# A change to a kernel

A Trainium2 kernel in Tile. Each change is traced through the code before it is run; then its result is given, and at the end why.

## The inputs

From the reference program:

~~~python
D_MODEL = 1024
BATCH = 1
SEQ = 512
DEPTH = 1
N_MEM = 256
EPS = 1e-6
MLSTM_HEADS = 4
MLSTM_HEAD_DIM = D_MODEL // MLSTM_HEADS
MLSTM_DIM = MLSTM_HEADS * MLSTM_HEAD_DIM
MLSTM_CHUNK = 128
CONV_WIDTH = 4
SGU_GROUPS = 8
SGU_GROUP_DIM = D_MODEL // SGU_GROUPS
SGU_DIM = SGU_GROUPS * SGU_GROUP_DIM
SGU_CHUNK = 128
N_BRANCH = 2
IN_WIDTHS = (2 * MLSTM_DIM, MLSTM_DIM, MLSTM_DIM, MLSTM_HEADS, MLSTM_HEADS, SGU_DIM, SGU_DIM, N_BRANCH * D_MODEL)
IN_DIM = sum(IN_WIDTHS)
SPLIT_POINTS = tuple(int(s) for s in np.cumsum(IN_WIDTHS)[:-1])
XATTN_HEADS = 4
XATTN_HEAD_DIM = D_MODEL // XATTN_HEADS
XATTN_DIM = XATTN_HEADS * XATTN_HEAD_DIM
MOE_GROUPS = 4
EXPERTS_PER_GROUP = 8
N_EXPERTS = MOE_GROUPS * EXPERTS_PER_GROUP
MOE_TOPK = 2
EXPERT_FF = D_MODEL // 2
MOE_BLOCK = 128
kernel_name = 'hybrid_mlstm_sgu_xattn_hmoe'
~~~

The reference program's inputs, by name, type and shape:

~~~text
x: float32 [1, 512, 1024]
mem: float32 [1, 256, 1024]
norm_mix_g: float32 [1, 1024]
w_in: float32 [1, 1024, 8200]
b_gate: float32 [1, 2048]
b_if: float32 [1, 8]
conv_w: float32 [1, 4, 2048]
conv_b: float32 [1, 2048]
mh_norm_g: float32 [1, 1024]
sgu_norm_g: float32 [1, 1024]
w_s: float32 [1, 8, 128, 128]
b_s: float32 [1, 8, 128]
w_out: float32 [1, 1024, 1024]
norm_x_g: float32 [1, 1024]
norm_mem_g: float32 [1, 1024]
w_xq: float32 [1, 1024, 1024]
w_xkv: float32 [1, 1024, 2048]
w_xo: float32 [1, 1024, 1024]
norm_moe_g: float32 [1, 1024]
w_rg: float32 [1, 1024, 4]
b_rg: float32 [1, 4]
w_re: float32 [1, 1024, 32]
b_re: float32 [1, 32]
w1: float32 [1, 32, 1024, 512]
w3: float32 [1, 32, 1024, 512]
w2: float32 [1, 32, 512, 1024]
norm_f_g: float32 [1024]
~~~

## The kernel

This version passes the check below. Parts that the changes do not touch are left out, as marked.

~~~python
from collections import deque
from contextlib import ExitStack
import numpy as np
import concourse.bass as bass
import concourse.tile as tile
from concourse import mybir
from concourse._compat import with_exitstack
import concourse._compat as _compat
def _warn_once_fixed(msg, *args, **kwargs):
    pass
_compat.warn_once_per_call_stack = _warn_once_fixed
_compat.log.warn_once_per_call_stack = _warn_once_fixed
try:
    import concourse.bass as _b
    _b.log.warn_once_per_call_stack = _warn_once_fixed
except Exception:
    pass
F32 = mybir.dt.float32
F32R = mybir.dt.float32r
BF = mybir.dt.bfloat16
I32 = mybir.dt.int32
AF = mybir.ActivationFunctionType
OP = mybir.AluOpType
AX = mybir.AxisListType
P = 128
D = 1024
S = 512
T = S // P
NMEM = 256
TM = NMEM // P
H = 4
DH = 256
EPS = 1e-6
NE = 32
FF = 512
CAP = 64
BIG = 1e30
SLOT = 2048
NSLOT = 16
NAMES = {}
@with_exitstack
def trunk(ctx: ExitStack, tc: tile.TileContext, a: dict, out: bass.AP, dbg=None):
    nc = tc.nc
    PE, DV, AC, PO = nc.tensor, nc.vector, nc.scalar, nc.gpsimd
    cst = ctx.enter_context(tc.tile_pool(name="cst", bufs=1))
    big = ctx.enter_context(tc.tile_pool(name="big", bufs=1))
    psp = ctx.enter_context(tc.tile_pool(name="psp", bufs=1, space=bass.MemoryType.PSUM))
    ctx.enter_context(tc.manual_schedule())
    def dump(name, ap):
        if dbg is not None and name in dbg:
            nc.sync.dma_start(dbg[name], ap)
    def view(pool, shape, dt, name, tag, bufs, width):
        free = shape[1:]
        NAMES.setdefault(tag, set()).add(name)
        n = int(np.prod(free))
        t = pool.tile([P, n], dt, name=name, tag=tag, bufs=bufs, padded_shape=[P, width])[0:shape[0]]
        if len(free) == 2:
            t = t.rearrange("p (a b) -> p a b", b=free[1])
        elif len(free) == 3:
            t = t.rearrange("p (a b c) -> p a b c", b=free[1], c=free[2])
        return t
    def slot(shape, dt=F32, name="m8"):
        return view(big, shape, dt, name, "m8", NSLOT, SLOT * (2 if dt == BF else 1))
    def k4(shape, dt=F32, name="k4"):
        return view(big, shape, dt, name, "k4", 6, 1028)
    def k2(shape, dt=F32, name="k2"):
        return view(big, shape, dt, name, "k2", 11, (S + 3) * (2 if dt == BF else 1))
    def sm(shape, dt=F32, name="sm"):
        return view(big, shape, dt, name, "sm", 24, 16)
    def md(shape, dt=F32, name="md"):
        return view(big, shape, dt, name, "md", 8, 128)
    def bank(shape, dt=F32, name="ps"):
        return view(psp, shape, dt, name, "ps", 8, 512)
    def rows(w, r0, n, c0, nc_):
        return w[r0:r0 + n, c0:c0 + nc_].rearrange("(k p) c -> p k c", p=P)
    w_in, w_out, w_xq, w_xkv, w_xo = (a[n][0] for n in ("w_in", "w_out", "w_xq", "w_xkv", "w_xo"))
    x_sb = cst.tile([P, T, D], F32, name="x_sb")
    xr = a["x"][0].rearrange("(t p) d -> p t d", p=P)
    def load_x(t):
        nc.sync.dma_start(x_sb[:, t], xr[:, t])
    load_x(0)
    def bcast(v, n, tl):
        nc.gpsimd.dma_start(tl, bass.AP(tensor=v.tensor, offset=v.offset, ap=[[0, P], [1, n]]))
    def gain(name, src, eng=None):
        g = k4([P, D], name=name)
        (eng or nc.gpsimd).dma_start(g, bass.AP(tensor=src.tensor, offset=src.offset, ap=[[0, P], [1, D]]))
        return g
    g_mix = gain("g_mix", a["norm_mix_g"], nc.scalar)
    ident = cst.tile([P, P], F32, name="ident")
    PO.memset(ident, 0.0)
    PO.affine_select(ident, ident, pattern=[[-1, P]], base=0, channel_multiplier=1,
                     compare_op=OP.not_equal, fill=1.0)
    mhalf = cst.tile([P, 16], F32, name="mhalf")
    PO.memset(mhalf, -0.5)
    class Stream:
        def __init__(self, items):
            self.items, self.raw, self.cut = items, {}, {}
        def load(self, i):
            if i < len(self.items) and i not in self.raw:
                w, r0, c0 = self.items[i]
                t = slot([P, 4, 512], name="raw")
                nc.sync.dma_start(t, rows(w, r0, 512, c0, 512))
                self.raw[i] = t
        def split(self, i):
            if i < len(self.items) and i not in self.cut:
                self.load(i)
                raw = self.raw[i]
                hi = slot([P, 4, 512], F32R, name="whi")
                lo = slot([P, 4, 512], F32R, name="wlo")
                for q in range(2):
                    s = slice(2 * q, 2 * q + 2)
                    AC.copy(hi[:, s], raw[:, s])
                    DV.tensor_sub(lo[:, s], raw[:, s], hi[:, s].bitcast(F32))
                self.cut[i] = (hi, lo)
        def at(self, i):
            self.split(i)
            return self.cut[i]
        def ahead(self, i):
            self.split(i + 1)
            self.load(i + 2)
            self.load(i + 3)
    Q0, V0, O0, I0, U0, SV0, G0 = 0, 2048, 3072, 4096, 4104, 5128, 6152
    order = []
    def blk(w, c0):
        order.extend([(w, 0, c0), (w, 512, c0)])
# ... lines 126 to 146 left out
    def nxt():
        r = ws.at(pos[0])
        pos[0] += 1
        return r
    def ahead():
        ws.ahead(pos[0] - 1)
    side = deque()
    def pump(n=1):
        while n > 0 and side:
            try:
                next(side[0])
                n -= 1
            except StopIteration:
                side.popleft()
    def drain():
        pump(10 ** 6)
    def rstd_of(ssq, n, width):
        m = sm([P, n], name="ms")
        DV.tensor_scalar(m, ssq, 1.0 / width, EPS, op0=OP.mult, op1=OP.add)
        r = sm([P, n], name="rs")
        PO.tensor_tensor(r, m, mhalf[:, :n], op=OP.pow)
        return r
    def norm_tok(src, g, dst):
        ssq = sm([P, 1], name="ssq")
        AC.activation(dst, src, AF.Square, accum_out=ssq)
        r = rstd_of(ssq, 1, D)
        DV.scalar_tensor_tensor(dst, src, r, g, op0=OP.mult, op1=OP.mult)
    def transposed(src, hi, lo, t):
        ps = bank([P, 4, P], name="pT")
        for k in range(4):
            PE.transpose(ps[:, k], src[:, k * P:(k + 1) * P], ident)
        ts = slice(t * P, (t + 1) * P)
        AC.copy(hi[:, :, ts], ps)
        DV.tensor_sub(lo[:, :, ts], ps, hi[:, :, ts].bitcast(F32))
    def xparts(n=S):
        return ([slot([P, 4, n], F32R, name=f"xh{i}") for i in range(2)],
                [slot([P, 4, n], F32R, name=f"xl{i}") for i in range(2)])
    def turn(xs, parts, t):
        for i in range(2):
            transposed(xs[:, i * 512:(i + 1) * 512], parts[0][i], parts[1][i], t)
    def norms(n, src, g, parts):
        xs = None
        for t in range(n + 1):
            new = None
            if t < n:
                new = k4([P, D], name="xs")
                norm_tok(src(t), g, new)
            if xs is not None:
                turn(xs, parts, t - 1)
            xs = new
            yield
    def three(ps, lh, ll, rh, rl, first, last):
        PE.matmul(ps, lh, rh, start=first, stop=False)
        PE.matmul(ps, ll, rh, start=False, stop=False)
        PE.matmul(ps, lh, rl, start=False, stop=last)
    def tok_unit(ps, parts, kh, w, t, first, last):
        hi, lo = w
        ts = slice(t * P, (t + 1) * P)
        for k in range(4):
            three(ps, parts[0][kh][:, k, ts], parts[1][kh][:, k, ts], hi[:, k], lo[:, k],
                  first and k == 0, last and k == 3)
    def block_tok(parts, evac, nt=T, pre=None, pumps=1):
        ps = {}
        for kh in range(2):
# ... lines 211 to 213 left out
            for t in range(nt):
# ... lines 215 to 223 left out
                pump(pumps)
    def block_T(parts, evac, pumps=1):
        ps = {}
        for kh in range(2):
# ... lines 228 to 249 left out
    def norm0(t):
        x0[t] = k4([P, D], name="xs")
        norm_tok(x_sb[:, t], g_mix, x0[t])
    norm0(0)
    ws.split(0)
    vrow = md([88, P], name="vrow")
    nc.scalar.dma_start(vrow[0:64], a["conv_w"][0].rearrange("j (c p) -> (j c) p", p=P))
    nc.scalar.dma_start(vrow[64:80], a["conv_b"][0].rearrange("(c p) -> c p", p=P))
    nc.scalar.dma_start(vrow[80:88], a["b_s"][0])
    vec = cst.tile([P, 88], F32, name="vec")
    wif = cst.tile([P, 8, 8], F32, name="wif")
    nc.scalar.dma_start(wif, w_in[:, I0:I0 + 8].rearrange("(k p) c -> p k c", p=P))
    bif = cst.tile([64, 1], F32, name="bif")
# ... lines 263 to 267 left out
    PO.affine_select(maskbig, maskbig, pattern=[[1, P]], base=0, channel_multiplier=-1,
                     compare_op=OP.is_ge, fill=BIG)
    sel = k2([4, 4, P], name="sel")
    PO.memset(sel, 1.0)
    PO.affine_select(sel, sel, pattern=[[-1, 4], [0, P]], base=0, channel_multiplier=1,
                     compare_op=OP.is_equal, fill=0.0)
    ones_r = md([4, P], name="ones_r")
    PO.memset(ones_r, 1.0)
    def pre0(t):
        if t + 1 < T:
            norm0(t + 1)
        turn(x0[t], xn, t)
# ... lines 280 to 284 left out
    def v_block(hb):
        for hh in range(2):
            vt[2 * hb + hh] = k4([P, T, DH + 1], name="v")
            PO.memset(vt[2 * hb + hh][:, :, DH:DH + 1], 1.0)
        def evac(t, ps):
            for hh in range(2):
                AC.copy(vt[2 * hb + hh][:, t, 0:DH], ps[:, hh * DH:(hh + 1) * DH])
        block_tok(xn, evac, pre=pre0 if hb == 0 else None)
# ... lines 293 to 295 left out
        def evac(m, ps):
            cb = which * 8 + hb * 4 + m
            xp = k2([P, S + 3], name="xp")
            PO.memset(xp[:, 0:3], 0.0)
            AC.copy(xp[:, 3:], ps)
            acc = k2([P, S], name="cacc")
            AC.activation(acc, ps, AF.Identity, bias=vec[:, 64 + cb:65 + cb],
                          scale=vec[:, 48 + cb:49 + cb])
            for j in (2, 1, 0):
                DV.scalar_tensor_tensor(acc, xp[:, j:j + S], vec[:, j * 16 + cb:j * 16 + cb + 1],
                                        acc, op0=OP.mult, op1=OP.add)
            AC.activation(dst[:, m], acc, AF.Silu)
        block_T(xn, evac)
    def if_block():
# ... lines 310 to 317 left out
        ps = bank([P, S], name="pif")
# ... lines 319 to 329 left out
        AC.activation(e, e, AF.Exp, scale=-1.0)
        AC.activation(e, e, AF.Ln, bias=1.0)
        DV.scalar_tensor_tensor(f, f, 0.0, e, op0=OP.min, op1=OP.subtract)
# ... lines 333 to 362 left out
        for n, kk in enumerate(sorted(srcs)):
# ... lines 364 to 366 left out
        cols = cst.tile([P, 14, 4], F32, name="cols")
# ... lines 368 to 376 left out
        for hh in range(2):
# ... lines 378 to 417 left out
    def o_block(hb):
        og[hb] = slot([P, T, 512], name="og")
        def evac(t, ps):
            AC.activation(og[hb][:, t], ps, AF.Sigmoid)
        block_tok(xn, evac)
    def gate_evac(c0, use):
        bg = k2([P, 512], name="bg")
        bcast(a["b_gate"][0, c0:c0 + 512], 512, bg)
        def evac(t, ps):
            z = k2([P, 512], name="gz")
            DV.tensor_tensor(z, ps, bg, op=OP.add)
            AC.activation(z, z, AF.Sigmoid)
            use(t, z)
        return evac
    sgw = {}
    def sgu_prep():
        wsn = slot([P, 8, P], name="wsn")
        nc.gpsimd.dma_start(wsn, a["w_s"][0].rearrange("g t s -> t g s"))
        PO.affine_select(wsn, wsn, pattern=[[0, 8], [-1, P]], base=0, channel_multiplier=1,
                         compare_op=OP.is_ge, fill=0.0)
        sgw["t"] = slot([P, 8, P], name="wsT")
        for _ in range(4):
            yield
        for i in range(2):
            ps = bank([P, 4, P], name="pws")
            for k in range(4):
                PE.transpose(ps[:, k], wsn[:, 4 * i + k], ident)
            AC.copy(sgw["t"][:, 4 * i:4 * i + 4], ps)
            yield
    for hb in range(2):
        if hb == 1:
            side.append(sgu_prep())
        v_block(hb)
        if hb == 0:
            pv_ = bank([P, 88], name="pvec")
            PE.transpose(pv_, vrow, ident[0:88, 0:88])
            AC.copy(vec, pv_)
            g_mh = gain("g_mh", a["mh_norm_g"])
            side.append(if_block())
        qk_block(hb, 0)
        qk_block(hb, 1)
# ... lines 459 to 461 left out
        def use(t, z, hb=hb):
            DV.tensor_mul(og[hb][:, t], og[hb][:, t], z)
# ... lines 464 to 469 left out
    svq = cst.tile([P, 2, T], F32, name="svq")
    def sv_block(hb):
        sv[hb] = slot([P, T, 512], name="sv")
        def evac(t, ps):
            AC.activation(sv[hb][:, t], ps, AF.Gelu_apprx_tanh)
            sq = k2([P, 512], name="sq")
            AC.activation(sq, sv[hb][:, t], AF.Square, accum_out=svq[:, hb, t:t + 1])
        block_tok(xn, evac)
# ... lines 478 to 489 left out
    def u_block(hb):
        ub[hb] = slot([P, T, 512], name="ub")
        def evac(t, ps):
            AC.activation(ub[hb][:, t], ps, AF.Gelu_apprx_tanh)
        block_tok(xn, evac)
    def mix(hb):
        for gl in range(4):
            g = hb * 4 + gl
            gs = slice(gl * P, (gl + 1) * P)
            ps = bank([P, T, P], name="mixp")
            PE.matmul(ps, sgw["t"][:, g], sv[hb][:, :, gs], start=True, stop=True)
            DV.scalar_tensor_tensor(ub[hb][:, :, gs], ps, vec[:, 80 + g:81 + g], ub[hb][:, :, gs],
                                    op0=OP.add, op1=OP.mult)
            yield
# ... lines 504 to 506 left out
        def use(t, z, hb=hb):
            DV.tensor_mul(z, z, ub[hb][:, t])
            DV.tensor_add(ya[hb][:, t], ya[hb][:, t], z)
        block_tok(xn, gate_evac(D + hb * 512, use))
        drain()
    yT = xparts()
    def half_tok(parts, kh, c, pumps=1):
        w = nxt()
        ahead()
        for t in range(T):
            ps = bank([P, 512], name="acc")
            tok_unit(ps, parts, kh, w, t, True, True)
            xs = x_sb[:, t, c * 512:(c + 1) * 512]
            DV.tensor_add(xs, xs, ps)
            pump(pumps)
# ... lines 522 to 525 left out
    def side_y1():
        for t in range(T):
            transposed(ya[1][:, t], yT[0][1], yT[1][1], t)
            yield
# ... lines 530 to 532 left out
    def mem_src(t):
        return mem_sb[t]
# ... lines 535 to 547 left out
    wt = {}
    def half_load(w, r0, nr, name):
        k = nr // P
        t = slot([P, k, 2048 // k], name=name)
        nc.sync.dma_start(t, w(r0, nr))
        return t
    def block_loads(tag, e):
        def of(w):
            if isinstance(e, int):
                return lambda r0, n: w[e, r0:r0 + n].rearrange("(k p) c -> p k c", p=P)
            return lambda r0, n: w[bass.ds(e, 1), r0:r0 + n].rearrange("o (k p) c -> p (o k) c", p=P)
        r = []
        for kh in range(2):
            for n, w in (("1", w1), ("3", w3)):
                r.append(((tag, n, kh), lambda w=w, kh=kh, n=n: half_load(of(w), kh * 512, 512, "we" + n)))
        for kh in range(2):
            r.append(((tag, "2", kh), lambda kh=kh: half_load(of(w2), kh * 256, 256, "we2")))
        return r
    todo = deque()
    for e in range(NE):
        todo.extend(block_loads(e, e))
    dyn = [False]
    def moe_load(n):
        for _ in range(n):
            if not todo and not dyn[0]:
                dyn[0] = True
                todo.extend(block_loads(NE, ov))
            if todo:
                k, f = todo.popleft()
                wt[k] = f()
    kt = slot([P, 8, NMEM], name="kt")
    vm = slot([P, TM, D], name="vm")
    xq_in = xparts()
    def later(f):
        yield
        f()
        yield
    side.append(norms(T, lambda t: x_sb[:, t], g_x, xq_in))
    for c in range(4):
        def evac(t, ps, c=c):
            if c >= 2:
                AC.copy(vm[:, t, (c - 2) * 512:(c - 1) * 512], ps)
                return
            kr = k2([P, 512], name="kr")
            AC.copy(kr, ps)
            def turn_k():
                pt = bank([P, 4, P], name="pT")
                for k in range(4):
                    PE.transpose(pt[:, k], kr[:, k * P:(k + 1) * P], ident)
                DV.tensor_copy(kt[:, 4 * c:4 * c + 4, t * P:(t + 1) * P], pt)
            side.append(later(turn_k))
# ... lines 599 to 601 left out
    oT = xparts()
# ... lines 603 to 625 left out
        def turn_p(hh, tp):
            if tp == 0:
                pTs[hh] = k4([P, TM, S], name="pT_sb")
            pr = prs[hh, tp]
            pt = bank([P, TM, 2, P], name="pT")
            for m in range(TM):
                for tt in range(2):
                    PE.transpose(pt[:, m, tt], pr[:, tt, m * P:(m + 1) * P], ident)
            AC.copy(pTs[hh][:, :, tp * 256:(tp + 1) * 256], pt.rearrange("p m a b -> p m (a b)"))
        def pv(hh, eb):
            h = 2 * hb + hh
            ps = bank([P, S], name="po")
            for m in range(TM):
                PE.matmul(ps, vm[:, m, h * DH + eb * P:h * DH + (eb + 1) * P], pTs[hh][:, m],
                          start=m == 0, stop=m == TM - 1)
            kk = 2 * hh + eb
            AC.copy(oT[0][hb][:, kk], ps)
            DV.tensor_sub(oT[1][hb][:, kk], ps, oT[0][hb][:, kk].bitcast(F32))
        for f, hh, i in ((score, 0, 0), (score, 0, 1), (score, 1, 0), (turn_p, 0, 0), (score, 1, 1),
                         (turn_p, 0, 1), (turn_p, 1, 0), (pv, 0, 0), (turn_p, 1, 1), (pv, 0, 1),
                         (pv, 1, 0), (pv, 1, 1)):
            f(hh, i)
            yield
    for hb in range(2):
        qx[hb] = slot([P, 4, S], name="qx")
        def evac(m, ps, hb=hb):
            AC.copy(qx[hb][:, m], ps)
        block_T(xq_in, evac, pumps=2)
        drain()
        side.append(attn(hb))
    half_tok(oT, 0, 0, pumps=2)
    half_tok(oT, 0, 1, pumps=2)
    drain()
    moe_load(5)
    half_tok(oT, 1, 0)
    moe_load(NSLOT - 12)
    g_moe = gain("g_moe", a["norm_moe_g"])
    wr = cst.tile([P, 8, 36], F32, name="wr")
    nc.gpsimd.dma_start(wr[:, :, 0:4], a["w_rg"][0].rearrange("(k p) c -> p k c", p=P))
    nc.gpsimd.dma_start(wr[:, :, 4:36], a["w_re"][0].rearrange("(k p) c -> p k c", p=P))
    br = cst.tile([P, 36], F32, name="br")
    bcast(a["b_rg"][0], 4, br[:, 0:4])
    bcast(a["b_re"][0], 32, br[:, 4:36])
    io8 = cst.tile([P, 8], F32, name="io8")
    PO.iota(io8, pattern=[[1, 8]], base=-8, channel_multiplier=0, allow_small_or_imprecise_dtypes=True)
    io64 = cst.tile([P, CAP], F32, name="io64")
    PO.iota(io64, pattern=[[1, CAP]], base=0, channel_multiplier=0, allow_small_or_imprecise_dtypes=True)
    io7 = cst.tile([P, 7], F32, name="io7")
    PO.iota(io7, pattern=[[CAP, 7]], base=CAP, channel_multiplier=0, allow_small_or_imprecise_dtypes=True)
    tri = cst.tile([P, P], BF, name="tri")
    PO.memset(tri, 1.0)
    PO.affine_select(tri, tri, pattern=[[1, P]], base=0, channel_multiplier=-1, compare_op=OP.is_gt, fill=0.0)
    identb = cst.tile([P, P], BF, name="identb")
    AC.copy(identb, ident)
    onesb = cst.tile([P, P], BF, name="onesb")
    PO.memset(onesb, 1.0)
    lg = cst.tile([P, T, 36], F32, name="lg")
    x3 = [slot([P, T, D], BF, name=f"x3{i}") for i in range(3)]
    xm, xmT = {}, {}
    def r_norm(t):
        xm[t] = k4([P, D], name="xs")
        norm_tok(x_sb[:, t], g_moe, xm[t])
    def r_turn(t):
        xmT[t] = k4([P, 8, P], name="xT")
        for i in range(2):
            ps = bank([P, 4, P], name="pT")
            for k in range(4):
                PE.transpose(ps[:, k], xm[t][:, (4 * i + k) * P:(4 * i + k + 1) * P], ident)
            if i == 0 or t < T - 1:
                AC.copy(xmT[t][:, 4 * i:4 * i + 4], ps)
            else:
                DV.tensor_copy(xmT[t][:, 4:8], ps)
    def r_logits(t):
        pl = bank([P, 36], name="pl")
        for k in range(8):
            PE.matmul(pl, xmT[t][:, k], wr[:, k], start=k == 0, stop=k == 7)
        DV.tensor_tensor(lg[:, t], pl, br, op=OP.add)
    def r_parts(t):
        AC.copy(x3[0][:, t], xm[t])
        PO.tensor_tensor(xm[t], xm[t], x3[0][:, t], op=OP.subtract)
        AC.copy(x3[1][:, t], xm[t])
        PO.tensor_tensor(x3[2][:, t], xm[t], x3[1][:, t], op=OP.subtract)
    def routing():
        for t in range(T):
            r_norm(t)
            if t >= 1:
                r_turn(t - 1)
            if t >= 2:
                r_logits(t - 2)
            if t == 2:
                r_parts(0)
            yield
    side.append(routing())
    half_tok(oT, 1, 1)
    drain()
    r_parts(1)
    r_logits(T - 2)
    r_turn(T - 1)
    r_logits(T - 1)
    moe_load(4)
    dump("x2", x_sb)
    dump("lg", lg)
    r_parts(2)
    def b2(ap, shape):
        return ap.to_broadcast(shape)
    def first_max(v, n, nm):
        m = sm([P, T, 1], name="mx" + nm)
        DV.tensor_reduce(m, v, axis=AX.X, op=OP.max)
        eq = md([P, T, n], name="eq" + nm)
        DV.tensor_tensor(eq, v, b2(m, [P, T, n]), op=OP.is_equal)
        io = io8[:, None, 0:n].to_broadcast([P, T, n])
        DV.tensor_tensor(eq, eq, io, op=OP.mult)
        ix = sm([P, T, 1], name="ix" + nm)
        DV.tensor_reduce(ix, eq, axis=AX.X, op=OP.min)
        oh = md([P, T, n], name="oh" + nm)
        DV.tensor_tensor(oh, io, b2(ix, [P, T, n]), op=OP.is_equal)
        return m, oh
# ... lines 743 to 745 left out
    DV.tensor_tensor(em, el.rearrange("p t (g e) -> p t g e", g=4),
                     goh[:, :, :, None].to_broadcast([P, T, 4, 8]), op=OP.mult)
    eg = md([P, T, 8], name="eg")
    DV.tensor_reduce(eg, em.rearrange("p t g e -> p t e g"), axis=AX.X, op=OP.add)
    m1, oh1 = first_max(eg, 8, "1")
    r_parts(T - 1)
    eg2 = md([P, T, 8], name="eg2")
    DV.scalar_tensor_tensor(eg2, oh1, -3e38, eg, op0=OP.mult, op1=OP.add)
    m2, oh2 = first_max(eg2, 8, "2")
    def spread(dst, src):
        DV.tensor_tensor(dst.rearrange("p t (g e) -> p t g e", g=4),
                         goh[:, :, :, None].to_broadcast([P, T, 4, 8]),
                         src[:, :, None, :].to_broadcast([P, T, 4, 8]), op=OP.mult)
    ch = md([P, T, 8], name="ch")
    DV.tensor_add(ch, oh1, oh2)
    A = cst.tile([P, T, NE], BF, name="A")
# ... lines 762 to 769 left out
    posm = cst.tile([P, T, NE], F32, name="posm")
    DV.tensor_tensor(posm, pp[:, 0:T], off_, op=OP.add)
    dump("posm", posm)
    def gating():
        ge = md([P, T, 4], name="gexp")
        DV.tensor_tensor(ge, gl, b2(gm, [P, T, 4]), op=OP.subtract)
        AC.activation(ge, ge, AF.Exp)
        gs = sm([P, T, 1], name="gsum")
        DV.tensor_reduce(gs, ge, axis=AX.X, op=OP.add)
        dd = sm([P, T, 1], name="dd")
        DV.tensor_sub(dd, m2, m1)
        AC.activation(dd, dd, AF.Exp)
        den = sm([P, T, 1], name="den")
        DV.scalar_tensor_tensor(den, dd, 1.0, gs, op0=OP.add, op1=OP.mult)
        g1 = sm([P, T, 1], name="g1")
        DV.reciprocal(g1, den)
        g2 = sm([P, T, 1], name="g2")
        DV.tensor_mul(g2, g1, dd)
        gt8 = md([P, T, 8], name="gt8")
        DV.tensor_tensor(gt8, oh1, b2(g1, [P, T, 8]), op=OP.mult)
        gt8b = md([P, T, 8], name="gt8b")
        DV.tensor_tensor(gt8b, oh2, b2(g2, [P, T, 8]), op=OP.mult)
        DV.tensor_add(gt8, gt8, gt8b)
        gate = md([P, T, NE], name="gate")
        spread(gate, gt8)
        for i in range(3):
            DV.tensor_copy(g3[:, :, :, i], gate)
            if i < 2:
                DV.tensor_sub(gate, gate, g3[:, :, :, i])
        nx = k2([P, NE, 7], name="nx")
        cnt = md([P, NE], name="cntf")
        DV.tensor_copy(cnt, pp[:, T])
        DV.tensor_tensor(nx, cnt[:, :, None].to_broadcast([P, NE, 7]),
                         io7[:, None, :].to_broadcast([P, NE, 7]), op=OP.is_gt)
        nxr = md([P, NE], name="nxr")
        DV.tensor_reduce(nxr, nx, axis=AX.X, op=OP.add)
        one = md([P, NE], name="one")
        PO.memset(one, 1.0)
        DV.tensor_tensor_scan(cume, one, nxr, 0.0, op0=OP.mult, op1=OP.add)
    g3 = cst.tile([P, T, NE, 3], BF, name="g3")
    cume = cst.tile([P, NE], F32, name="cume")
    io32 = cst.tile([P, NE], F32, name="io32")
    PO.iota(io32, pattern=[[1, NE]], base=0, channel_multiplier=0, allow_small_or_imprecise_dtypes=True)
    def over(j, name):
        le = md([P, NE], name="le")
        DV.tensor_scalar(le, cume, j, None, op0=OP.is_le)
        ej = sm([P, 1], name="ej")
        DV.tensor_reduce(ej, le, axis=AX.X, op=OP.add)
        DV.tensor_tensor(le, le, cume, op=OP.mult)
        b = sm([P, 1], name="bj")
        DV.tensor_reduce(b, le, axis=AX.X, op=OP.max)
        DV.tensor_sub(b, b, j)
        DV.tensor_scalar(b, b, float(CAP), -float(CAP), op0=OP.mult, op1=OP.add)
        oe = md([P, NE], name="oe")
        DV.tensor_scalar(oe, io32, ej, None, op0=OP.is_equal)
        ei = cst.tile([P, 1], I32, name="ei" + name)
        DV.tensor_scalar(ei, ej, float(NE - 1), None, op0=OP.min)
        pr = md([P, T, NE], name="opr")
        DV.tensor_tensor(pr, posm, oe[:, None, :].to_broadcast([P, T, NE]), op=OP.mult)
        cur = cst.tile([P, T, 1], F32, name="cur" + name)
        DV.tensor_reduce(cur, pr, axis=AX.X, op=OP.add)
        DV.tensor_scalar(cur, cur, b, None, op0=OP.add)
        gg = cst.tile([P, T, 1, 3], BF, name="gov" + name)
        gp = k2([P, T, 3, NE], name="gp")
        for t in range(T):
            DV.tensor_tensor(gp[:, t], g3[:, t].rearrange("p e q -> p q e"),
                             oe[:, None, :].to_broadcast([P, 3, NE]), op=OP.mult)
        with nc.allow_low_precision("one of the summands is not zero"):
            DV.tensor_reduce(gg[:, :, 0], gp, axis=AX.X, op=OP.add)
        return ei, cur, gg
    def onehot(n, ps_):
        oh = k2([P, T, n, CAP], BF, name="oh")
        for t in range(T):
            DV.tensor_tensor(oh[:, t], io64[:, None, :].to_broadcast([P, n, CAP]),
                             ps_[:, t, :, None].to_broadcast([P, n, CAP]), op=OP.is_equal)
        return oh
    def gather(oh, n, xg, i):
        ps = bank([P, 4, n * CAP], name="pg")
        for k in range(4):
            kk = 4 * i + k
            for t in range(T):
                for q in range(3):
                    PE.matmul(ps[:, k], x3[q][:, t, kk * P:(kk + 1) * P],
                              oh[:, t].rearrange("p n c -> p (n c)"),
                              start=t == 0 and q == 0, stop=t == T - 1 and q == 2)
        if i == 0:
            AC.copy(xg[:, 0:4], ps)
        else:
            DV.tensor_copy(xg[:, 4:8], ps)
    def gates_of(oh, gs_):
        n = len(gs_)
        pg = bank([P, n, 3], name="pgate")
        for i, g in enumerate(gs_):
            for t in range(T):
                PE.matmul(pg[64:128, i], oh[:, t, i], g(t), start=t == 0, stop=t == T - 1)
        gc = sm([P, n], name="gc")
        DV.tensor_reduce(gc[64:128], pg[64:128], axis=AX.X, op=OP.add)
        return gc
    def slots_T(oh, n):
        pt = bank([P, T, P], BF, name="pOT")
        for t in range(T):
            PE.transpose(pt[0:n * CAP, t], oh[:, t].rearrange("p n c -> p (n c)"), identb)
        oT_ = k2([P, T, P], F32R, name="ohT")
        AC.copy(oT_[0:n * CAP], pt[0:n * CAP])
        return oT_
    def up(w, xg, par):
        ps = bank([P, FF], name="h13")
        xs_ = slice(par * CAP, (par + 1) * CAP)
        for k in range(8):
            for i, n in enumerate("13"):
                PE.matmul(ps[i * 64:(i + 1) * 64], xg[:, k, xs_], w[n, k // 4][:, k % 4],
                          start=k == 0, stop=k == 7)
        return ps
    def act(ps, gc):
        si = k2([P, FF], name="si")
        AC.activation(si[64:128], ps[0:64], AF.Silu)
        hh = k2([P, FF], name="hh")
        DV.scalar_tensor_tensor(hh[64:128], ps[64:128], gc, si[64:128], op0=OP.mult, op1=OP.mult)
        return hh
    def turn_h(hh):
        pt = bank([P, 4, 64], name="phT")
        for f in range(4):
            PE.transpose(pt[:, f], hh[64:128, f * P:(f + 1) * P], ident[64:128, 64:128])
        hT = k2([P, 4, 64], name="hT")
        AC.copy(hT, pt)
        return hT
    def down(w, hT):
        po = bank([P, 512], name="po")
        for f in range(4):
            for dh in range(2):
                PE.matmul(po[dh * 64:(dh + 1) * 64], hT[:, f], w["2", f // 2][:, f % 2, dh * 512:(dh + 1) * 512],
                          start=f == 0, stop=f == 3)
        return po
    def parts(po, o_h, o_l, par):
        for dh in range(2):
            d_, s_ = slice(par * 64, par * 64 + 64), slice(dh * 64, dh * 64 + 64)
            cs = slice(dh * 512, (dh + 1) * 512)
            AC.copy(o_h[d_, cs], po[s_])
            DV.tensor_sub(o_l[d_, cs], po[s_], o_h[d_, cs].bitcast(F32))
    def combine(oT_, o_h, o_l, n, ts=range(T)):
        r = slice(0, n * CAP)
        for t in ts:
            for dh in range(2):
                cs = slice(dh * 512, (dh + 1) * 512)
                ps = bank([P, 512], name="pc")
                PE.matmul(ps, oT_[r, t], o_h[r, cs], start=True, stop=False)
                PE.matmul(ps, oT_[r, t], o_l[r, cs], start=False, stop=True)
                DV.tensor_add(x_sb[:, t, cs], x_sb[:, t, cs], ps)
    def of_expert(e):
        return {k[1:]: v for k, v in wt.items() if k[0] == e}
    oh = onehot(2, posm[:, :, 0:2])
    xg = k4([P, 8, 2 * CAP], name="xg")
    gather(oh, 2, xg, 0)
    gather(oh, 2, xg, 1)
    gating()
    jz = sm([P, 1], name="jz")
    PO.memset(jz, 0.0)
    ei, ocur, ogate = over(jz, "0")
    ov = nc.values_load(ei[0:1, 0:1], engines=[mybir.EngineType.SP], min_val=0, max_val=NE - 1)
    gc = None
    late = None
    NB = NE // 2
    for p in range(NB + 1):
        n = 2 if p < NB else 1
        nn = 2 if p + 1 < NB else 1
        for par in range(n):
            e = 2 * p + par
            w = of_expert(e)
            ps = up(w, xg, par)
            moe_load(4)
            if gc is None:
                gc = gates_of(oh, [lambda t, e=e: g3[:, t, e] for e in (0, 1)])
            hh = act(ps, gc[64:128, par:par + 1])
            if par == 0:
                if late:
                    combine(*late, ts=(0, 1))
                hT = turn_h(hh)
                oT_ = slots_T(oh, n)
                if late:
                    combine(*late, ts=(2, 3))
                    late = None
                if p < NB:
                    ohn = onehot(nn, posm[:, :, e + 2:e + 4] if nn == 2 else ocur)
            else:
                xgn = k4([P, 8, nn * CAP], name="xg")
                gather(ohn, nn, xgn, 0)
                hT = turn_h(hh)
                gcn = gates_of(ohn, [lambda t, f=f: g3[:, t, f] for f in (e + 1, e + 2)] if nn == 2
                               else [lambda t: ogate[:, t, 0]])
                gather(ohn, nn, xgn, 1)
            po = down(w, hT)
            moe_load(2)
            if par == 0:
                o_h = k4([P, D], F32R, name="o_h")
                o_l = k4([P, D], F32R, name="o_l")
            parts(po, o_h, o_l, par)
        late = (oT_, o_h, o_l, n)
        if p < NB:
            oh, xg, gc = ohn, xgn, gcn
        if p == NB - 1:
            g_f = gain("g_f", a["norm_f_g"])
    combine(*late)
    total = cst.tile([P, 1], I32, name="total")
    DV.tensor_scalar(total, cume[:, NE - 1:NE], -1.0, 0.0, op0=OP.add, op1=OP.max)
    more = nc.values_load(total[0:1, 0:1], min_val=0, max_val=NE)
    jt = cst.tile([P, 1], F32, name="jt")
    PO.memset(jt, 0.0)
    with tc.For_i(0, more):
        DV.tensor_scalar(jt, jt, 1.0, None, op0=OP.add)
        ei1, cur1, gov1 = over(jt, "1")
        ov1 = nc.values_load(ei1[0:1, 0:1], engines=[mybir.EngineType.SP], min_val=0, max_val=NE - 1)
        w = {k[1:]: f() for k, f in block_loads("x", ov1)}
        oh1_ = onehot(1, cur1)
        xg1 = k4([P, 8, CAP], name="xg")
        gather(oh1_, 1, xg1, 0)
        gather(oh1_, 1, xg1, 1)
        gc1 = gates_of(oh1_, [lambda t: gov1[:, t, 0]])
        o_h = k4([P, D], F32R, name="o_h")
        o_l = k4([P, D], F32R, name="o_l")
        oT1 = slots_T(oh1_, 1)
        po = down(w, turn_h(act(up(w, xg1, 0), gc1[64:128, 0:1])))
        parts(po, o_h, o_l, 0)
        combine(oT1, o_h, o_l, 1)
    dump("x3", x_sb)
    of = out[0].rearrange("(t p) d -> p t d", p=P)
    for t in range(T):
        y = k4([P, D], name="yo")
        norm_tok(x_sb[:, t], g_f, y)
        nc.sync.dma_start(of[:, t], y)
_INS = ['x', 'mem', 'norm_mix_g', 'w_in', 'b_gate', 'b_if', 'conv_w', 'conv_b', 'mh_norm_g', 'sgu_norm_g',
        'w_s', 'b_s', 'w_out', 'norm_x_g', 'norm_mem_g', 'w_xq', 'w_xkv', 'w_xo', 'norm_moe_g', 'w_rg', 'b_rg',
        'w_re', 'b_re', 'w1', 'w3', 'w2', 'norm_f_g']
def kernel(**inputs):
# ... lines 1003 to 1006 left out
    for name in _INS:
        v = np.ascontiguousarray(inputs[name])
        arrays[f"in_{name}"] = v
        args[name] = nc.dram_tensor(f"in_{name}", v.shape, mybir.dt.from_np(v.dtype), kind="ExternalInput").ap()
    o = nc.dram_tensor("out_0", (1, S, D), F32, kind="ExternalOutput").ap()
# ... lines 1012 to 1016 left out
~~~

## The check

Each version is built for the chip and then run in the instruction-level simulator with its race detector on. The run must end, and the outputs must be finite and agree with the reference within bounds. A version can fail by a data race, a semaphore race, a deadlock, NaN or inf, wrong values, a read of memory that it has not written, or a refusal by the build. The simulator fills memory that was never written with NaN and refuses most reads of bytes that still belong to an earlier tile. Tile gives a tile its slot at its first write; tiles of one tag take their slots in the order in which the code first writes them, while other ready work may be reordered; a deadlock over slots is found when the kernel is built. The race detector takes semaphore waits and drains, with what follows from them, as order. Queue order serves between TensorE's matmuls and transposes, except in the row-tile case below; on another engine it does not order a compute instruction's write after an earlier compute instruction's read, whatever the distance. It also counts as data races, when nothing orders them, two engines on one PSUM bank and 32-partition quadrant, reads included; two matmuls from different row tiles of one tiling mode into one bank and quadrant; and two Pool instructions in which different Q7 cores both read or both write the same 16 partitions, the cores being counted from each operand's start partition. A wait on an engine's compute instruction covers its earlier compute instructions. Most reads of SBUF or PSUM bytes last written under another tensor's name are refused, padding included.

## Change 1, to the kernel above

~~~diff
--- before.py
+++ after.py
@@ -37,6 +37,7 @@
 BIG = 1e30
 SLOT = 2048
 NSLOT = 16
+LATE = 1
 NAMES = {}
 @with_exitstack
 def trunk(ctx: ExitStack, tc: tile.TileContext, a: dict, out: bass.AP, dbg=None):
@@ -252,11 +253,12 @@
         norm_tok(x_sb[:, t], g_mix, x0[t])
     norm0(0)
     ws.split(0)
-    vrow = md([88, P], name="vrow")
+    vrow = md([96, P], name="vrow")
     nc.scalar.dma_start(vrow[0:64], a["conv_w"][0].rearrange("j (c p) -> (j c) p", p=P))
     nc.scalar.dma_start(vrow[64:80], a["conv_b"][0].rearrange("(c p) -> c p", p=P))
     nc.scalar.dma_start(vrow[80:88], a["b_s"][0])
-    vec = cst.tile([P, 88], F32, name="vec")
+    nc.scalar.dma_start(vrow[88:96], a["norm_moe_g"][0].rearrange("(c p) -> c p", p=P))
+    vec = cst.tile([P, 96], F32, name="vec")
     wif = cst.tile([P, 8, 8], F32, name="wif")
     nc.scalar.dma_start(wif, w_in[:, I0:I0 + 8].rearrange("(k p) c -> p k c", p=P))
     bif = cst.tile([64, 1], F32, name="bif")
@@ -449,8 +451,8 @@
             side.append(sgu_prep())
         v_block(hb)
         if hb == 0:
-            pv_ = bank([P, 88], name="pvec")
-            PE.transpose(pv_, vrow, ident[0:88, 0:88])
+            pv_ = bank([P, 96], name="pvec")
+            PE.transpose(pv_, vrow, ident[0:96, 0:96])
             AC.copy(vec, pv_)
             g_mh = gain("g_mh", a["mh_norm_g"])
             side.append(if_block())
@@ -566,15 +568,10 @@
     todo = deque()
     for e in range(NE):
         todo.extend(block_loads(e, e))
-    dyn = [False]
     def moe_load(n):
-        for _ in range(n):
-            if not todo and not dyn[0]:
-                dyn[0] = True
-                todo.extend(block_loads(NE, ov))
-            if todo:
-                k, f = todo.popleft()
-                wt[k] = f()
+        for _ in range(min(n, len(todo))):
+            k, f = todo.popleft()
+            wt[k] = f()
     kt = slot([P, 8, NMEM], name="kt")
     vm = slot([P, TM, D], name="vm")
     xq_in = xparts()
@@ -657,9 +654,6 @@
     half_tok(oT, 0, 1, pumps=2)
     drain()
     moe_load(5)
-    half_tok(oT, 1, 0)
-    moe_load(NSLOT - 12)
-    g_moe = gain("g_moe", a["norm_moe_g"])
     wr = cst.tile([P, 8, 36], F32, name="wr")
     nc.gpsimd.dma_start(wr[:, :, 0:4], a["w_rg"][0].rearrange("(k p) c -> p k c", p=P))
     nc.gpsimd.dma_start(wr[:, :, 4:36], a["w_re"][0].rearrange("(k p) c -> p k c", p=P))
@@ -672,6 +666,8 @@
     PO.iota(io64, pattern=[[1, CAP]], base=0, channel_multiplier=0, allow_small_or_imprecise_dtypes=True)
     io7 = cst.tile([P, 7], F32, name="io7")
     PO.iota(io7, pattern=[[CAP, 7]], base=CAP, channel_multiplier=0, allow_small_or_imprecise_dtypes=True)
+    io32 = cst.tile([P, NE], F32, name="io32")
+    PO.iota(io32, pattern=[[1, NE]], base=0, channel_multiplier=0, allow_small_or_imprecise_dtypes=True)
     tri = cst.tile([P, P], BF, name="tri")
     PO.memset(tri, 1.0)
     PO.affine_select(tri, tri, pattern=[[1, P]], base=0, channel_multiplier=-1, compare_op=OP.is_gt, fill=0.0)
@@ -679,53 +675,62 @@
     AC.copy(identb, ident)
     onesb = cst.tile([P, P], BF, name="onesb")
     PO.memset(onesb, 1.0)
+    g_col = vec[:, 88:96]
+    DV.tensor_tensor(wr, wr, g_col[:, :, None].to_broadcast([P, 8, 36]), op=OP.mult)
     lg = cst.tile([P, T, 36], F32, name="lg")
-    x3 = [slot([P, T, D], BF, name=f"x3{i}") for i in range(3)]
-    xm, xmT = {}, {}
-    def r_norm(t):
-        xm[t] = k4([P, D], name="xs")
-        norm_tok(x_sb[:, t], g_moe, xm[t])
-    def r_turn(t):
-        xmT[t] = k4([P, 8, P], name="xT")
-        for i in range(2):
-            ps = bank([P, 4, P], name="pT")
-            for k in range(4):
-                PE.transpose(ps[:, k], xm[t][:, (4 * i + k) * P:(4 * i + k + 1) * P], ident)
-            if i == 0 or t < T - 1:
-                AC.copy(xmT[t][:, 4 * i:4 * i + 4], ps)
-            else:
-                DV.tensor_copy(xmT[t][:, 4:8], ps)
+    ssq2 = cst.tile([P, T, 2], F32, name="ssq2")
+    x3 = []
+    xT, rr, xd = {}, {}, {}
+    def r_half(t, i):
+        ps = bank([P, 4, P], name="pT")
+        for k in range(4):
+            PE.transpose(ps[:, k], x_sb[:, t, (4 * i + k) * P:(4 * i + k + 1) * P], ident)
+        sq = k2([P, 512], name="sq")
+        AC.activation(sq, x_sb[:, t, i * 512:(i + 1) * 512], AF.Square, accum_out=ssq2[:, t, i:i + 1])
+        xT[t, i] = k2([P, 4, P], name="xT")
+        AC.copy(xT[t, i], ps)
+        if i == 1:
+            sq_ = sm([P, 1], name="sq2")
+            DV.tensor_add(sq_, ssq2[:, t, 0:1], ssq2[:, t, 1:2])
+            rr[t] = rstd_of(sq_, 1, D)
     def r_logits(t):
         pl = bank([P, 36], name="pl")
         for k in range(8):
-            PE.matmul(pl, xmT[t][:, k], wr[:, k], start=k == 0, stop=k == 7)
-        DV.tensor_tensor(lg[:, t], pl, br, op=OP.add)
-    def r_parts(t):
-        AC.copy(x3[0][:, t], xm[t])
-        PO.tensor_tensor(xm[t], xm[t], x3[0][:, t], op=OP.subtract)
-        AC.copy(x3[1][:, t], xm[t])
-        PO.tensor_tensor(x3[2][:, t], xm[t], x3[1][:, t], op=OP.subtract)
-    def routing():
+            PE.matmul(pl, xT[t, k // 4][:, k % 4], wr[:, k], start=k == 0, stop=k == 7)
+        DV.scalar_tensor_tensor(lg[:, t], pl, rr[t], br, op0=OP.mult, op1=OP.add)
+    def r_parts0(t):
+        AC.activation(x3[0][:, t], x_sb[:, t], AF.Copy, scale=rr[t])
+        xd[t] = k4([P, D], name="xd")
+        if t < T - 1:
+            DV.scalar_tensor_tensor(xd[t], x_sb[:, t], rr[t], x3[0][:, t], op0=OP.mult, op1=OP.subtract)
+        else:
+            AC.activation(xd[t], x_sb[:, t], AF.Copy, scale=rr[t])
+            PO.tensor_tensor(xd[t], xd[t], x3[0][:, t], op=OP.subtract)
+    def r_parts1(t):
+        AC.copy(x3[1][:, t], xd[t])
+        PO.tensor_tensor(x3[2][:, t], xd[t], x3[1][:, t], op=OP.subtract)
+    def routing(i):
+        yield
         for t in range(T):
-            r_norm(t)
-            if t >= 1:
-                r_turn(t - 1)
-            if t >= 2:
-                r_logits(t - 2)
-            if t == 2:
-                r_parts(0)
+            r_half(t, i)
+            if i == 1 and t >= 1:
+                r_logits(t - 1)
+                r_parts0(t - 1)
+                r_parts1(t - 1)
             yield
-    side.append(routing())
+    side.append(routing(0))
+    half_tok(oT, 1, 0)
+    moe_load(NSLOT - 12)
+    x3.extend(slot([P, T, D], BF, name=f"x3{i}") for i in range(3))
+    side.append(routing(1))
     half_tok(oT, 1, 1)
     drain()
-    r_parts(1)
-    r_logits(T - 2)
-    r_turn(T - 1)
     r_logits(T - 1)
+    r_parts0(T - 1)
+    r_parts1(T - 1)
     moe_load(4)
     dump("x2", x_sb)
     dump("lg", lg)
-    r_parts(2)
     def b2(ap, shape):
         return ap.to_broadcast(shape)
     def first_max(v, n, nm):
@@ -748,7 +753,6 @@
     eg = md([P, T, 8], name="eg")
     DV.tensor_reduce(eg, em.rearrange("p t g e -> p t e g"), axis=AX.X, op=OP.add)
     m1, oh1 = first_max(eg, 8, "1")
-    r_parts(T - 1)
     eg2 = md([P, T, 8], name="eg2")
     DV.scalar_tensor_tensor(eg2, oh1, -3e38, eg, op0=OP.mult, op1=OP.add)
     m2, oh2 = first_max(eg2, 8, "2")
@@ -803,13 +807,16 @@
                          io7[:, None, :].to_broadcast([P, NE, 7]), op=OP.is_gt)
         nxr = md([P, NE], name="nxr")
         DV.tensor_reduce(nxr, nx, axis=AX.X, op=OP.add)
+        DV.tensor_copy(flag, nxr)
         one = md([P, NE], name="one")
-        PO.memset(one, 1.0)
+        DV.tensor_scalar(one, io32, float(LATE), None, op0=OP.is_ge)
+        DV.tensor_sub(nxr, nxr, one)
+        DV.tensor_scalar(nxr, nxr, 0.0, None, op0=OP.max)
+        DV.memset(one, 1.0)
         DV.tensor_tensor_scan(cume, one, nxr, 0.0, op0=OP.mult, op1=OP.add)
     g3 = cst.tile([P, T, NE, 3], BF, name="g3")
     cume = cst.tile([P, NE], F32, name="cume")
-    io32 = cst.tile([P, NE], F32, name="io32")
-    PO.iota(io32, pattern=[[1, NE]], base=0, channel_multiplier=0, allow_small_or_imprecise_dtypes=True)
+    flag = cst.tile([P, NE], I32, name="flag")
     def over(j, name):
         le = md([P, NE], name="le")
         DV.tensor_scalar(le, cume, j, None, op0=OP.is_le)
@@ -820,6 +827,9 @@
         DV.tensor_reduce(b, le, axis=AX.X, op=OP.max)
         DV.tensor_sub(b, b, j)
         DV.tensor_scalar(b, b, float(CAP), -float(CAP), op0=OP.mult, op1=OP.add)
+        lt = sm([P, 1], name="lt")
+        DV.tensor_scalar(lt, ej, float(LATE), -float(CAP), op0=OP.is_ge, op1=OP.mult)
+        DV.tensor_add(b, b, lt)
         oe = md([P, NE], name="oe")
         DV.tensor_scalar(oe, io32, ej, None, op0=OP.is_equal)
         ei = cst.tile([P, 1], I32, name="ei" + name)
@@ -837,25 +847,20 @@
         with nc.allow_low_precision("one of the summands is not zero"):
             DV.tensor_reduce(gg[:, :, 0], gp, axis=AX.X, op=OP.add)
         return ei, cur, gg
-    def onehot(n, ps_):
-        oh = k2([P, T, n, CAP], BF, name="oh")
-        for t in range(T):
-            DV.tensor_tensor(oh[:, t], io64[:, None, :].to_broadcast([P, n, CAP]),
-                             ps_[:, t, :, None].to_broadcast([P, n, CAP]), op=OP.is_equal)
-        return oh
-    def gather(oh, n, xg, i):
+    def onehot(oh, i, ps_):
+        DV.tensor_tensor(oh[:, :, i], io64[:, None, :].to_broadcast([P, T, CAP]),
+                         ps_.to_broadcast([P, T, CAP]), op=OP.is_equal)
+    def gather(oh, i, n, xg, h):
         ps = bank([P, 4, n * CAP], name="pg")
         for k in range(4):
-            kk = 4 * i + k
+            kk = 4 * h + k
             for t in range(T):
                 for q in range(3):
                     PE.matmul(ps[:, k], x3[q][:, t, kk * P:(kk + 1) * P],
-                              oh[:, t].rearrange("p n c -> p (n c)"),
+                              oh[:, t, i:i + n].rearrange("p n c -> p (n c)"),
                               start=t == 0 and q == 0, stop=t == T - 1 and q == 2)
-        if i == 0:
-            AC.copy(xg[:, 0:4], ps)
-        else:
-            DV.tensor_copy(xg[:, 4:8], ps)
+        DV.tensor_tensor(xg[:, 4 * h:4 * h + 4, i * CAP:(i + n) * CAP], ps,
+                         g_col[:, 4 * h:4 * h + 4, None].to_broadcast([P, 4, n * CAP]), op=OP.mult)
     def gates_of(oh, gs_):
         n = len(gs_)
         pg = bank([P, n, 3], name="pgate")
@@ -872,13 +877,15 @@
         oT_ = k2([P, T, P], F32R, name="ohT")
         AC.copy(oT_[0:n * CAP], pt[0:n * CAP])
         return oT_
-    def up(w, xg, par):
+    def up(w, xg, par, loads=0):
         ps = bank([P, FF], name="h13")
         xs_ = slice(par * CAP, (par + 1) * CAP)
         for k in range(8):
             for i, n in enumerate("13"):
                 PE.matmul(ps[i * 64:(i + 1) * 64], xg[:, k, xs_], w[n, k // 4][:, k % 4],
                           start=k == 0, stop=k == 7)
+            if k % 4 == 3:
+                moe_load(loads)
         return ps
     def act(ps, gc):
         si = k2([P, FF], name="si")
@@ -903,93 +910,107 @@
     def parts(po, o_h, o_l, par):
         for dh in range(2):
             d_, s_ = slice(par * 64, par * 64 + 64), slice(dh * 64, dh * 64 + 64)
-            cs = slice(dh * 512, (dh + 1) * 512)
-            AC.copy(o_h[d_, cs], po[s_])
-            DV.tensor_sub(o_l[d_, cs], po[s_], o_h[d_, cs].bitcast(F32))
+            AC.copy(o_h[dh][d_], po[s_])
+            DV.tensor_sub(o_l[dh][d_], po[s_], o_h[dh][d_].bitcast(F32))
     def combine(oT_, o_h, o_l, n, ts=range(T)):
         r = slice(0, n * CAP)
         for t in ts:
             for dh in range(2):
                 cs = slice(dh * 512, (dh + 1) * 512)
                 ps = bank([P, 512], name="pc")
-                PE.matmul(ps, oT_[r, t], o_h[r, cs], start=True, stop=False)
-                PE.matmul(ps, oT_[r, t], o_l[r, cs], start=False, stop=True)
+                PE.matmul(ps, oT_[r, t], o_h[dh][r], start=True, stop=False)
+                PE.matmul(ps, oT_[r, t], o_l[dh][r], start=False, stop=True)
                 DV.tensor_add(x_sb[:, t, cs], x_sb[:, t, cs], ps)
+    def halves(f, name):
+        t = f([P, 2, 512], F32R, name=name)
+        return [t[:, 0], t[:, 1]]
+    def block(w, pos_, gate_):
+        oh = k2([P, T, 1, CAP], BF, name="oh")
+        onehot(oh, 0, pos_)
+        xg = k2([P, 8, CAP], name="xg1")
+        for h in range(2):
+            gather(oh, 0, 1, xg, h)
+        gc = gates_of(oh, [gate_])
+        oT_ = slots_T(oh, 1)
+        po = down(w, turn_h(act(up(w, xg, 0), gc[64:128, 0:1])))
+        o_h = [k2([P, 512], F32R, name="o_h") for _ in range(2)]
+        o_l = [k2([P, 512], F32R, name="o_l") for _ in range(2)]
+        parts(po, o_h, o_l, 0)
+        combine(oT_, o_h, o_l, 1)
     def of_expert(e):
         return {k[1:]: v for k, v in wt.items() if k[0] == e}
-    oh = onehot(2, posm[:, :, 0:2])
+    oh = k2([P, T, 2, CAP], BF, name="oh")
+    onehot(oh, 0, posm[:, :, 0:1])
     xg = k4([P, 8, 2 * CAP], name="xg")
-    gather(oh, 2, xg, 0)
-    gather(oh, 2, xg, 1)
+    for h in range(2):
+        gather(oh, 0, 1, xg, h)
+    onehot(oh, 1, posm[:, :, 1:2])
     gating()
-    jz = sm([P, 1], name="jz")
-    PO.memset(jz, 0.0)
-    ei, ocur, ogate = over(jz, "0")
-    ov = nc.values_load(ei[0:1, 0:1], engines=[mybir.EngineType.SP], min_val=0, max_val=NE - 1)
     gc = None
     late = None
     NB = NE // 2
-    for p in range(NB + 1):
-        n = 2 if p < NB else 1
-        nn = 2 if p + 1 < NB else 1
-        for par in range(n):
+    for p in range(NB):
+        for par in range(2):
             e = 2 * p + par
             w = of_expert(e)
-            ps = up(w, xg, par)
-            moe_load(4)
+            ps = up(w, xg, par, 2 if e < LATE else 0)
             if gc is None:
                 gc = gates_of(oh, [lambda t, e=e: g3[:, t, e] for e in (0, 1)])
+                for h in range(2):
+                    gather(oh, 1, 1, xg, h)
             hh = act(ps, gc[64:128, par:par + 1])
             if par == 0:
                 if late:
                     combine(*late, ts=(0, 1))
                 hT = turn_h(hh)
-                oT_ = slots_T(oh, n)
+                oT_ = slots_T(oh, 2)
                 if late:
                     combine(*late, ts=(2, 3))
                     late = None
-                if p < NB:
-                    ohn = onehot(nn, posm[:, :, e + 2:e + 4] if nn == 2 else ocur)
+                if p + 1 < NB:
+                    ohn = k2([P, T, 2, CAP], BF, name="oh")
+                    for i in range(2):
+                        onehot(ohn, i, posm[:, :, e + 2 + i:e + 3 + i])
+            elif p + 1 < NB:
+                xgn = k4([P, 8, 2 * CAP], name="xg")
+                gather(ohn, 0, 2, xgn, 0)
+                hT = turn_h(hh)
+                gcn = gates_of(ohn, [lambda t, f=f: g3[:, t, f] for f in (e + 1, e + 2)])
+                gather(ohn, 0, 2, xgn, 1)
             else:
-                xgn = k4([P, 8, nn * CAP], name="xg")
-                gather(ohn, nn, xgn, 0)
                 hT = turn_h(hh)
-                gcn = gates_of(ohn, [lambda t, f=f: g3[:, t, f] for f in (e + 1, e + 2)] if nn == 2
-                               else [lambda t: ogate[:, t, 0]])
-                gather(ohn, nn, xgn, 1)
             po = down(w, hT)
-            moe_load(2)
             if par == 0:
-                o_h = k4([P, D], F32R, name="o_h")
-                o_l = k4([P, D], F32R, name="o_l")
+                o_h = halves(k4, "o_h")
+                o_l = halves(k4, "o_l")
             parts(po, o_h, o_l, par)
-        late = (oT_, o_h, o_l, n)
-        if p < NB:
+            if e < LATE:
+                moe_load(2)
+                continue
+            if e == NE - 1:
+                combine(oT_, o_h, o_l, 2)
+            again = nc.values_load(flag[0:1, e:e + 1], min_val=0, max_val=7)
+            with tc.If(again > 0):
+                pos2 = sm([P, T, 1], name="pos2")
+                DV.tensor_scalar(pos2, posm[:, :, e:e + 1], -float(CAP), None, op0=OP.add)
+                block(w, pos2, lambda t, e=e: g3[:, t, e])
+            moe_load(6)
+        late = (oT_, o_h, o_l, 2)
+        if p + 1 < NB:
             oh, xg, gc = ohn, xgn, gcn
-        if p == NB - 1:
+        if p == NB - 2:
             g_f = gain("g_f", a["norm_f_g"])
-    combine(*late)
     total = cst.tile([P, 1], I32, name="total")
-    DV.tensor_scalar(total, cume[:, NE - 1:NE], -1.0, 0.0, op0=OP.add, op1=OP.max)
+    DV.tensor_copy(total, cume[:, NE - 1:NE])
     more = nc.values_load(total[0:1, 0:1], min_val=0, max_val=NE)
     jt = cst.tile([P, 1], F32, name="jt")
     PO.memset(jt, 0.0)
     with tc.For_i(0, more):
-        DV.tensor_scalar(jt, jt, 1.0, None, op0=OP.add)
         ei1, cur1, gov1 = over(jt, "1")
         ov1 = nc.values_load(ei1[0:1, 0:1], engines=[mybir.EngineType.SP], min_val=0, max_val=NE - 1)
         w = {k[1:]: f() for k, f in block_loads("x", ov1)}
-        oh1_ = onehot(1, cur1)
-        xg1 = k4([P, 8, CAP], name="xg")
-        gather(oh1_, 1, xg1, 0)
-        gather(oh1_, 1, xg1, 1)
-        gc1 = gates_of(oh1_, [lambda t: gov1[:, t, 0]])
-        o_h = k4([P, D], F32R, name="o_h")
-        o_l = k4([P, D], F32R, name="o_l")
-        oT1 = slots_T(oh1_, 1)
-        po = down(w, turn_h(act(up(w, xg1, 0), gc1[64:128, 0:1])))
-        parts(po, o_h, o_l, 0)
-        combine(oT1, o_h, o_l, 1)
+        block(w, cur1, lambda t: gov1[:, t, 0])
+        DV.tensor_scalar(jt, jt, 1.0, None, op0=OP.add)
     dump("x3", x_sb)
     of = out[0].rearrange("(t p) d -> p t d", p=P)
     for t in range(T):
~~~

### Trace

1. Inventory, in diff order.
- `vrow` 88 to 96 rows (tag md), `vec` [P,96], a fourth DMA, the transpose into bank `pvec` widened.
- `moe_load` loses its dynamic tail.
- `g_moe` goes; `io32` moves up; `wr` is scaled by `g_col`.
- Routing becomes `r_half`, `r_logits`, `r_parts0`, `r_parts1`, with `sq` and `xT` on k2, `xd` on k4, and `ssq2` in cst.
- `x3` slots are made after `moe_load(NSLOT - 12)`.
- `gating` writes `flag` and lowers `nxr`; `over` subtracts a further CAP for late experts.
- `onehot`, `gather`, `up`, `parts`, `combine` change form; `halves` and `block` are new.
- The expert loop gets `tc.If(again > 0)`; the tail loop starts at `jt` = 0.

2. `vrow`. Are all 96 rows written before the transpose? DMAs fill 0:64, 64:80, 80:88 and 88:96. The identity slice is [96,96] and the output [P,96] is 384 bytes of a 2 KiB bank. `vec[p, 88+c]` holds g[c*128+p]. `wr` is laid out by "(k p) c -> p k c", so its k and p match. md width is 128 and the free size is 128.

3. Column halves. `routing(0)` reads columns 0:512; `half_tok(oT, 1, 0)` is their last writer before routing. Its pump at t=0 only meets the leading `yield`. At t=1 comes `r_half(0,0)`, at t=2 `r_half(1,0)`, at t=3 `r_half(2,0)`, each behind its `DV.tensor_add`. Then `routing(1)` is queued. In `half_tok(oT, 1, 1)`, t=0 runs `r_half(3,0)`. At t=1 StopIteration pops the first generator and the second gives its leading `yield`. At t=2 comes `r_half(0,1)`, at t=3 `r_half(1,1)` with the logits and parts of token tile 0. `drain()` finishes t=2 and t=3. Every read follows the add it needs.

4. Does `ssq2[:, t, 0:1]` exist when summed? The i=0 pass wrote all four with `accum_out`, before any i=1 pass. `rr[t]` is made at i=1, and `r_logits(t)` comes later. The logits are rr * sum(x * g * w) + br, the same algebra as before.

5. k2 pressure in routing: four `xT[t,0]`, up to two `xT[t,1]`, and `sq`: about 7 of 11. On k4 only `xd` is cycled, and `g_moe` is gone.

6. `r_parts0`. `AF.Copy, scale=rr[t]` has a [P,1] pointer scale, which the Trainium skill's ScalarE page allows ("immediates or per-partition pointer operands"). The output is bf16 into SBUF. `DV.scalar_tensor_tensor` has `x_sb` and `x3[0]`, both from partition 0. The last t has a Pool subtract in SBUF. No PSUM operand reaches Pool.

7. m8 slots. Loads before the experts are 5 + 4 + 4 = 13, and `x3` takes 3: 16. Are the loads inside `up` too early? For e=0, `moe_load(2)` comes after k=3, when the matmuls on `("1",0)` and `("3",0)` are already issued, so two slots can be released by work that does not wait on the loads. After k=7 two more follow, and after `down` two more: 19 loaded. At e=1 its six are read, then `moe_load(6)` gives 25. Before expert e≥1 the count is 13+6e, and 6(e+1) are needed: 7 spare. The end is held by `min(n, len(todo))`. All of `w` remains live across the `If`, because `block` reads it there; the load of six stands after it.

8. Initial gather. `onehot(oh, 0, ...)` writes half of `oh`; `gather(oh, 0, 1, ...)` reads `oh[:, t, 0:1]` only. It writes `xg[:, :, 0:64]`, which `up` for par 0 reads. `onehot(oh, 1, ...)` runs before `gates_of`, and the gather for column 1 comes before `up` for e=1. Nothing unwritten is read. Each k group in bank `pg` ends before the next `start`, so clearing the bank's bits loses no open sum.

9. `gather` evacuation: `DV.tensor_tensor` has one PSUM input and `g_col` broadcast from SBUF, legal. Since `x3` now lacks g, multiplying after the gather restores it for both `up` halves.

10. `gating`. `nxr` counts cnt > 64, 128, ..., 448; `flag` takes it as int32, at most 7, matching `max_val=7`. `one` is 0 for e=0 and 1 from e=1, so `nxr` becomes the extra blocks beyond the second for late experts and all extra blocks for e=0. Is `one` wrong for the scan? `DV.memset(one, 1.0)` resets it, and its write after read is in Tile's dependency tracking. `flag` is assigned before `gating()` is called.

11. `over` at j=0, cnt[0]=130: cume[0]=2, ej=0, b=-64, lt=0, so block 1. At j=1, b=-128, block 2. For expert 5 with cnt 130: nxr is 2-1=1; the first j gives b=-64, lt=-64, total -128: block 2. Block 1 was done in the `If` by `-float(CAP)`. `jt` rises at the body's end and the trip count is `cume[:, NE-1]`, with no off-by-one. The rows defining `off_` are left out; the old `over` already shifted unassigned positions by the same kind of multiple, so the value range asked of it does not grow.

12. `block`. `oh` [P,T,1,64] and `xg1` [P,8,64] are 256 and 512 elements, inside k2's width. Outputs: `gc[64:128]`, `hh[64:128]`, then `po` in two 64-row halves; `parts` with par 0 writes rows 0:64 of all four tiles; `combine(..., 1)` reads `r` = 0:64. All rows read are written. Peak k2 is `oT_` and `ohn` outside plus roughly five to seven inside, within 11. Would long-lived `ohn` block rotation? `x3` stays put while 192 weight tiles pass through its tag, so slots come from a free pool.

13. Main `combine`. `halves` gives `t[:, 0]` and `t[:, 1]` of one k4 tile, 1024 elements of 1028. Both par writes precede use, either in the next pair or at `e == NE - 1`. For p=15 `late` is consumed at par 0 and the new pair at e=31, once each. Blocks in an `If` add to `x_sb`, so order against `late` does not alter the sum beyond rounding. k4 peak: `xg` or `xgn`, `o_h`, `o_l`, `g_f`: 4 of 6.

14. Could the `If` leave unbalanced semaphores when skipped, or run out of registers over 31 `values_load` calls on all engines? Tile treats an `If` as a unit and generates its own waits, and `more` is already loaded on all engines. Register lifetimes are the builder's matter; the printed lines show each `again` used once. This stays a residual risk.

15. Banks: `pg`, `pgate`, `pOT`, `h13`, `phT`, `po`, `pc` are each evacuated soon after, and `bank` has 8. Row-tile changes, such as `turn_h` at 64:128 against `combine` at 0:64, use separate bank tiles. A reused bank waits for its evacuation.

16. Weighing: no certain fault appears. The riskiest new access is the reuse of `w` and of pool slots inside `tc.If`; `moe_load(6)` standing after the block closes the weight side, and the k2 count closes the other. The forecast is a pass, with the conditional's build behaviour as the main doubt.

Verdict before the run: it passes the check (chance of passing: 72 in 100).

### Result

The version deadlocked.

~~~text
DeadlockException: Deadlock detected!
Tile oh_5219 (needed by I-5216, BassTileConditionalBlock from kernel.py::993) is waiting for a slot of tag 'k2' of pool 'big' (bufs=11); only 2 of that tag's slots are held (by ohT_5025, oh_5027), but this control-flow block can't start until as many are free as its body uses.
If the tiles on a line above must be live at the same time, raise bufs= for their tag or give some of them another tag.
  line 1033, in kernel: with tile.TileContext(nc) as tc:
~~~

## Trying a fix

The `tc.If` block cannot start: of `k2`'s 11 slots, `ohT_5025` and `oh_5027` hold 2, leaving 9. These are `oT_`, still needed by the pair's `combine`, and `ohn`, needed by the next pair. The body runs `block`, which makes `oh`, `xg1`, `ohT`, `si`, `hh`, `hT`, two `o_h` and two `o_l`: 10 tiles. The likely demand is therefore 10 against 9. The two list lines in `block` that put all four output halves on `k2` set it off. One repair is to take at least one tile off `k2` without crowding another tag. `k4` holds at most `xg`, `o_h`, `o_l` and `g_f` at a conditional, so it has room for one tile with both `o_h` halves. The same line serves the tail loop, where `gp` makes 11. More `bufs` would cost SBUF space.

~~~diff
--- before.py
+++ after.py
@@ -934,5 +934,5 @@
         oT_ = slots_T(oh, 1)
         po = down(w, turn_h(act(up(w, xg, 0), gc[64:128, 0:1])))
-        o_h = [k2([P, 512], F32R, name="o_h") for _ in range(2)]
+        o_h = halves(k4, "o_h")
         o_l = [k2([P, 512], F32R, name="o_l") for _ in range(2)]
         parts(po, o_h, o_l, 0)
~~~

The body now takes 8 `k2` tiles against 9 free and 1 `k4` tile against at least 2 free, the tightest point being e=30 with `g_f` loaded. The tail loop takes 9 `k2` tiles. `combine` still reads only rows 0:64, which `parts` writes. The banks rotate through 8 slots, all released before the block. What remains is the conditional's own build, its register loads on every engine, and any fault that the deadlock hid. Chance of passing: 66 in 100.

The patched version passed the check.

The run bears out that two `k2` tiles fewer let the block start: the body made 10 and now makes 8. It does not separate 9 from 8, so the least sufficient saving is not shown, and the patched version was not run on a chip. The patch cures the fault for the check. It gives up one spare `k4` slot. Moving `xg1` to `k4` is another place, giving 9 against 9, unrun.

## Why change 1 failed

What decides is how many tiles the body makes, not how many live at once inside: the message asks for "as many are free as its body uses". A body may make more than `bufs`: `block` calls `bank` 15 times against 8 slots, and the patched version keeps that. Before the change no conditional stood in the expert loop, so no block had to start while the next pair's tiles were held.

On a chip. The build stops while the instructions are being ordered, so no program exists and nothing reaches a chip.

The trace in hindsight. Step 12 went wrong: "Peak k2 is `oT_` and `ohn` outside plus roughly five to seven inside, within 11." It named the two outside holders correctly, but took an estimated live peak inside the body for what the block must find free at its start. Listing the `k2(` calls reached from `block`, helpers included, would have settled it before the run.

Step 14 noted "Tile treats an `If` as a unit" but asked only about semaphores and registers, not about slots reserved for that unit. Step 16 then relied on the false count: "the k2 count closes the other".

No step counted the tail loop either. In the failing version its body used the whole limit of the tag and left no room for a held tile; the patched version leaves two slots over.

The weight-slot count of step 7 (13 loads plus three `x3` slots) holds for the failing version.

To carry over. When straight-line code is moved into a `tc.If` or loop body, count every tile of each tag that the body makes, helpers included, and add the tiles of that tag made before it that are still needed in it or after it. While any such tile that the body does not itself use is held when the block is to start, the sum, not the live peak, must fit `bufs`; with none held, the body can make more than `bufs` and reuse slots, as `block` does with `ps`.
